# A change to a kernel

A Trainium2 kernel in raw Bass. Each change is traced through the code before it is run; then its result is given, and at the end why.

## The inputs

From the reference program:

~~~python
D_MODEL = 1024
BATCH = 1
SEQ = 512
DEPTH = 2
DEC_BATCH = 8
DEC_SEQ = 4
PAST_LEN = 2048
PAGE_SIZE = 128
D_MIX = D_MODEL
H_A = 4
DK_A = 128
DV_A = 128
CONV_W = 4
DELTA_CHUNK = 64
H_B = 4
HD_B = 64
DILATED = ((128, 1), (512, 4), (2048, 16))
MAX_WINDOW = 2048
WIN_STEPS = 128
BLK = 128
H_C = 4
DC = 32
DV_C = 2 * DC
NUM_BUCKETS = 32
REL_MAX_DIST = 2048
H_BIAS = H_B + H_C
D_FF = 2816
EPS = 1e-6
A_QK = H_A * DK_A
A_V = H_A * DV_A
A_CONV_CH = 2 * A_QK + A_V
A_Z = A_V
B_W = H_B * HD_B
C_QK = H_C * 2 * DC
C_V = H_C * DV_C
PROJ_SPLITS = (A_CONV_CH, A_CONV_CH + A_Z, A_CONV_CH + A_Z + H_A, A_CONV_CH + A_Z + 2 * H_A,
               A_CONV_CH + A_Z + 2 * H_A + 3 * B_W)
D_IN = PROJ_SPLITS[-1] + 2 * C_QK + C_V
kernel_name = 'hybrid_delta_dilated_diff_decoder_step'
~~~

The reference program's inputs, by name, type and shape:

~~~text
x_prompt: float32 [1, 512, 1024]
x_sample: float32 [8, 4, 1024]
state_delta: float32 [2, 8, 4, 128, 128]
state_conv: float32 [2, 8, 3, 1536]
cache_win_k: float32 [2, 8, 2048, 4, 64]
cache_win_v: float32 [2, 8, 2048, 4, 64]
cache_k: float32 [2, 160, 128, 4, 64]
cache_v: float32 [2, 160, 128, 4, 64]
page_table: int32 [8, 16]
w_in: float32 [2, 1024, 3592]
conv_w: float32 [2, 4, 1536]
a_log: float32 [2, 4]
dt_bias: float32 [2, 4]
a_norm_w: float32 [2, 128]
lambda_q1: float32 [2, 32]
lambda_k1: float32 [2, 32]
lambda_q2: float32 [2, 32]
lambda_k2: float32 [2, 32]
c_norm_w: float32 [2, 64]
rel_bias: float32 [32, 8]
w_out: float32 [2, 1024, 1024]
norm_ffn1: float32 [2, 1024]
w1_gate: float32 [2, 1024, 2816]
w1_up: float32 [2, 1024, 2816]
w1_down: float32 [2, 2816, 1024]
norm_mix: float32 [2, 1024]
norm_ffn2: float32 [2, 1024]
w2_gate: float32 [2, 1024, 2816]
w2_up: float32 [2, 1024, 2816]
w2_down: float32 [2, 2816, 1024]
final_norm: float32 [1024]
~~~

## The kernel

This version passes the check below. Parts that the changes do not touch are left out, as marked.

~~~python
from contextlib import ExitStack
import numpy as np
import concourse.bass as bass
from concourse import mybir
F32 = mybir.dt.float32
I32 = mybir.dt.int32
U32 = mybir.dt.uint32
ACT = mybir.ActivationFunctionType
ALU = mybir.AluOpType
AX = mybir.AxisListType.X
ds = bass.ds
D, DEPTH, FF, EPS = 1024, 2, 2816, 1e-6
SEQ, NB_S, T_S = 512, 8, 4
NS = NB_S * T_S
NT = SEQ + NS
HALF = NT // 2
KD = D // 128
NF = FF // 128
NH, DK, CONV_CH, CONV_W = 4, 128, 1536, 4
D_IN = 3592
BA_COL, BC_COL = 2048, 2056
NZ = 28
PAST, PAGE, PAGES, POOL_PAGES = 2048, 128, 16, 160
U_TAB = 2304
U_MAX = PAST + T_S - 1
NEG = -1.0e30
RING = 4
# ... lines 28 to 30 left out
    at, where = 0, {}
# ... lines 32 to 37 left out
def constant_arrays():
# ... lines 39 to 62 left out
    b4, hh, mm, tt = p // 32, p // 8 % 4, p // 4 % 2, p % 4
# ... lines 64 to 88 left out
    e[32] = np.where(count > 0, np.log(np.maximum(count, 1)), NEG)
    e[33] = np.where(dist >= 0, 0.0, NEG)
    pick = np.zeros((2, 8), np.float32)
    pick[0, :4] = 1.0
# ... lines 93 to 113 stand in the diff
    with ExitStack() as ctx:
        def sb(name, *shape, dt=F32):
            return ctx.enter_context(nc.sbuf_tensor(name, [128, *shape], dt))
        xT = sb("residual", KD, NT)
        hT = sb("normed_or_mixed", KD, NT)
        work = sb("hidden_or_projected", NZ * NT)
        wslot = sb("weight_slots", 2, 2048)
        strips = sb("prompt_bias", 8, SEQ)
# ... lines 122 to 125 left out
        vtok = sb("values_by_token", 5, 512)
# ... lines 127 to 129 left out
        lay_conv = sb("layer_conv", 48)
# ... lines 131 to 139 left out
        ps = ctx.enter_context(nc.psum_tensor("banks", [128, 8, 512], F32))
        flat = ps[:, :, :].rearrange("p b n -> p (b n)")
        def C(name, rows=128):
            lo, hi = where[name]
            return con[0:rows, lo:hi]
        def carve(tensor, start, *shape):
            n = int(np.prod(shape))
            v = tensor[:, start:start + n]
            if len(shape) == 2:
                v = v.rearrange("p (a b) -> p a b", a=shape[0])
            if len(shape) == 3:
                v = v.rearrange("p (a b c) -> p a b c", a=shape[0], b=shape[1])
            return v, start + n
# ... lines 153 to 167 left out
        y_rows, _ = carve(work, 0, 5, D)
# ... lines 169 to 178 left out
        at = 0
        k_rows, at = carve(arena, at, 5, 512)
        conv_tail, at = carve(arena, at, 12, 27)
        conv_out, at = carve(arena, at, CONV_CH)
        conv_in, at = carve(arena, at, CONV_CH)
        xs, at = carve(arena, at, 12, 8, 7)
        cvt, at = carve(arena, at, 2, NT)
        sq, at = carve(arena, at, 2, NT)
        rn, at = carve(arena, at, 2, NT)
        assert at <= 9900
        at = 0
# ... lines 190 to 193 left out
        gc, at = carve(arena, at, 4)
        kde, at = carve(arena, at, 4)
        ecol, at = carve(arena, at, 4)
        bege, at = carve(arena, at, 4)
        assert at <= 9900
        at = 0
        t = {}
        t["st"] = arena[:, 0:4096].rearrange("p (h b v) -> p h b v", h=4, b=8)
        at = 4096
# ... lines 203 to 208 left out
        sgc, at = carve(arena, at, 4)
        skde, at = carve(arena, at, 4)
        secol, at = carve(arena, at, 4)
        sbege, at = carve(arena, at, 4)
        assert at <= 9900
        vblk = carve(work, 0, 8, 128)[0], carve(work, 1024, 8, 128)[0]
        dead = 16 * NT
        c_rows, at = carve(work, 0, RING, 4, 256)
        c_kt, at = carve(work, at, 2, 2, 512)
        c_s, at = carve(work, at, PAST + NS)
        assert at <= dead
        b_rows, at = carve(work, 0, 2, 8, 256)
# ... lines 221 to 226 stand in the diff
        c_mx, start = carve(arena, at, 4)
        c_pt, at = carve(arena, start, 17, 64)
        qc_all, qend = arena[:, at:at + 1152], at + 1152
        b_pt, at = carve(arena, start, 9, 128)
        qb_all, at = arena[:, at:at + 2176], at + 2176
        at = max(qend, at)
        cv_rows, v_end = carve(arena, at, RING, 4, 256)
        bv_rows, v_end2 = carve(arena, at, 2, 8, 256)
        assert max(v_end, v_end2) <= 9900
# ... lines 236 to 248 left out
        p_pt, at = carve(arena, at, 2, 4, 128)
        p_mx, at = carve(arena, at, 2, 8)
# ... lines 251 to 255 left out
        def alone(eng):
            eng.sem_inc(s["passed"], 1)
        def window_block(blk):
            return (128 * blk, 128) if blk < 4 else (512 + 96 * (blk - 4), 96)
        def half(bank, h):
            return ps[:, bank + h, 0:HALF]
        def both(bank):
            return ps[:, bank:bank + 2, 0:HALF]
# ... lines 264 to 270 left out
        def _(sp):
            def ld(dst, src, name, inc=16):
                return sp.dma_start(dst, src).then_inc(s[name], inc)
# ... lines 274 to 294 left out
            for pg in range(4):
                src = bass.AP(tensor=A["page_table"].tensor, offset=pg, ap=[[0, 32], [4, 32]])
# ... lines 297 to 300 left out
            for h in range(8):
                src = bass.AP(tensor=scratch.tensor, offset=h * U_TAB + U_MAX - 384 - 127, ap=[[1, 128], [1, SEQ]])
# ... lines 303 to 310 left out
                   bass.AP(tensor=scratch.tensor, offset=off, ap=[[0, 8], [U_TAB, 4], [1, PAST + T_S]]), "in_rows")
            def load_gate(l, w, f, slot):
                for i, name in enumerate((f"w{w + 1}_gate", f"w{w + 1}_up")):
                    dst = wslot[:, slot, 1024 * i:1024 * i + 1024].rearrange("p (k n) -> p k n", k=KD)
                    src = A[name][ds(l, 1), :, ds(f * 128, 128)].rearrange("l (k p) n -> p (l k) n", p=128)
                    ld(dst, src, f"w_loaded{slot}")
            def load_down(l, w, o, slot):
                dst = wslot[:, slot, 0:11 * 128].rearrange("p (k n) -> p k n", k=11)
                src = A[f"w{w + 1}_down"][ds(l, 1), slot * 1408:slot * 1408 + 1408, ds(o * 128, 128)]
                ld(dst, src.rearrange("l (k p) n -> p (l k) n", p=128), f"w_loaded{slot}", 32)
            def load_wide(l, name, col, slot):
                dst = wslot[:, slot, :].rearrange("p (k n) -> p k n", k=KD)
                src = A[name][ds(l, 1), :, ds(col, 256)].rearrange("l (k p) n -> p (l k) n", p=128)
                ld(dst, src, f"w_loaded{slot}", 32)
            def ffn_loads(l, w):
# ... lines 326 to 332 left out
                with sp.Fori(1, 11) as j:
                    for slot in range(2):
                        sp.wait_ge(s["gu_done"], it * 22 + j * 2 + slot - 1)
                        load_gate(l, w, j * 2 + slot, slot)
                for slot in range(2):
                    sp.wait_ge(s["gu_done"], it * 22 + 21 + slot)
                    load_down(l, w, 0, slot)
                with sp.Fori(1, 8) as o:
                    for slot in range(2):
# ... lines 342 to 353 stand in the diff
                        load_wide(l, "w_in", j * 512 + slot * 256, slot)
                with sp.Fori(4, 7) as j:
                    for slot in range(2):
                        sp.wait_ge(s["proj_done"], l * 28 + 4 * j + 2 * slot - 2)
                        load_wide(l, "w_in", j * 512 + slot * 256 + 8, slot)
                for slot in range(2):
                    sp.wait_ge(s["proj_done"], l * 28 + 26 + 2 * slot)
                    load_wide(l, "w_out", slot * 256, slot)
                sp.wait_ge(s["state_done"], l * 5 + 5)
                for h in range(NH):
                    ld(t["st"][:, h], A["state_delta"][ds(l, 1), :, h].rearrange("l b k v -> k (l b) v"), "st_in")
                def load_window(name, dst, n, slot, sem):
                    rows = A[name][ds(l, 1), ds(n, 1)].rearrange("l b p h d -> (l b p) (h d)")
# ... lines 367 to 385 left out
        def _(gp):
            def st(dst, src, name):
                return gp.dma_start(dst, src).then_inc(s[name], 16)
            with gp.Fori(0, DEPTH) as l:
# ... lines 390 to 403 left out
                def load_chunk(name, n):
                    tag, dst = ("ck", c_rows) if name == "cache_k" else ("cv", cv_rows)
                    gp.wait_ge(s[tag + "_free"], l * 32 + n + 1)
                    alone(gp)
                    rows = A[name].rearrange("l n (k r) h d -> (l n k) (r h d)", r=4)
# ... lines 409 to 438 left out
        def _(pe):
# ... lines 440 to 446 left out
            def turn(out, in_, rows=128):
                return pe.transpose(out, in_, ident[0:rows, 0:rows])
# ... lines 449 to 511 left out
            def project(l):
# ... lines 513 to 533 left out
                for b in range(5):
                    n = 128 if b < 4 else NS
                    a = 2 + 2 * (b % 2)
                    if b >= 2:
                        pe.wait_ge(s["rows_a"], l * 5 + b - 1)
                        pe.wait_ge(s["rows_v"], l * 5 + b - 1)
                    for i, tile in enumerate((18, 19, 20, 21, 24, 25, 26, 27)):
                        mm = turn(ps[0:n, a + i // 4, 128 * (i % 4):128 * (i % 4) + 128], z[:, tile, 128 * b:128 * b + n])
                    mm.then_inc(s["rows_mm"], 1)
                pe.wait_ge(s["conv_tail"], l + 1)
                pe.wait_ge(s["rows_v"], l * 5 + 4)
# ... lines 545 to 555 stand in the diff
                for h in range(2):
                    mm = pe.matmul(half(2 * (u % 2), h), ones, sqb[:, u % 2, h * HALF:(h + 1) * HALF],
                                   start=True, stop=True)
                mm.then_inc(s["gmm"], 1)
            def chunk(l, c):
                it = l * 4 + c
                pe.wait_ge(s["staged"], it + 1)
                for h in range(NH):
                    turn(ps[:, 0, 128 * h:128 * h + 128], m["kc"][:, h, :])
# ... lines 565 to 687 left out
            def group_c(l, g):
                G = l * 2 + g
# ... lines 690 to 714 left out
                mm.then_inc(s["csn"], 1)
                pe.wait_ge(s["comb"], G + 1)
                for blk in range(16):
                    pe.matmul(ps[:, blk // 8, 64 * (blk % 8):64 * (blk % 8) + 64], c_s[:, 128 * blk:128 * blk + 128],
                              comb[:, :], start=True, stop=True)
                pe.matmul(ps[0:NS, 2, 0:64], c_s[:, PAST:PAST + NS], comb[:, :], start=True, stop=True).then_inc(s["cpt_mm"], 1)
                pe.wait_ge(s["cpt_sb"], G + 1)
# ... lines 722 to 737 stand in the diff
                    pe.wait_ge(s["bkt_a"], l * 8 + b + 1)
                    pe.wait_ge(s["bkt_v"], l * 8 + b + 1)
                    for pair in range(2):
                        for i, n in ((0, 512), (1, 384)):
                            mm = pe.matmul(ps[:, i, 0:n], qb_of(b, pair), b_kt[:, b % 2, pair, 512 * i:512 * i + n],
                                           start=b == 0 and pair == 0, stop=b == 7 and pair == 1)
                    mm.then_inc(s["bs_mm"], 1)
                for b in range(NB_S):
# ... lines 746 to 758 left out
                for b in range(NB_S):
                    for pair in range(2):
                        mm = pe.matmul(ps[:, 2, 0:NS], qb_of(b, pair), z[:, 18 + pair, SEQ:NT],
                                       start=b == 0 and pair == 0, stop=b == 7 and pair == 1)
                mm.then_inc(s["bsn"], 1)
                pe.wait_ge(s["bp"], l + 1)
                for blk in range(8):
                    lo, n = window_block(blk)
                    turn(flat[0:n, 128 * blk:128 * blk + 128], b_s[:, lo:lo + n])
                turn(ps[0:NS, 2, 0:128], b_s[:, KEYS_B:KEYS_B + NS]).then_inc(s["bpt_mm"], 1)
# ... lines 769 to 783 stand in the diff
                        pe.wait_ge(s["p_max"], l * 32 + u - 1)
                    for mp in range(maps(u)):
                        tq, tk, lo, n = qk_of(u, mp)
# ... lines 787 to 789 left out
                    mm.then_inc(s["p_mm"], 1)
                def turned(u):
                    pe.wait_ge(s["p_soft"], l * 32 + u + 1)
# ... lines 793 to 814 left out
            def w_out(l):
                pe.wait_ge(s["gdone"], l * 14 + 16)
                for o in range(8):
                    slot = o // 2 % 2
                    pe.wait_ge(s[f"w_loaded{slot}"], (l * 47 + 26 + o // 4 + 1) * 32)
                    if o >= 4:
                        pe.wait_ge(s["x_out"], l * 8 + o - 3)
# ... lines 822 to 825 left out
                                           hT[:, k, h * HALF:(h + 1) * HALF], start=k == 0, stop=k == KD - 1)
                    mm.then_inc(s["out_done"], 1)
            with pe.Fori(0, DEPTH) as l:
# ... lines 829 to 834 stand in the diff
                    with pe.Fori(0, 2) as j:
                        for u in range(2):
                            square_sums(l * 14 + base + j * 2, u, C("ones"), sq)
                with pe.Fori(0, 4) as c:
                    chunk(l, c)
                sample_chunk(l)
                with pe.Fori(0, 2) as j:
                    for u in range(2):
                        square_sums(l * 14 + 8 + j * 2, u, C("ones"), sq2)
                with pe.Fori(0, 2) as g:
# ... lines 845 to 863 left out
        def _(act):
# ... lines 865 to 867 left out
            def copy(out, in_, scale=1.0):
                return act.activation(out, in_, ACT.Copy, scale=scale)
# ... lines 870 to 874 left out
            def norm(n):
                act.wait_ge(s["x_new"], n + 1)
                for k in range(KD):
                    act.activation(hT[:, k, :], xT[:, k, :], ACT.Square).then_inc(s["sq_done"], 1)
                act.wait_ge(s["ssq_done"], n + 1)
                act.activation(tok(gated[:, 0, :]), both(0), ACT.Sqrt, bias=eps, scale=1.0 / D).then_inc(s["rms"], 1)
            def ffn(l, w):
                it = l * 2 + w
                with act.Fori(0, 11) as j:
                    for slot in range(2):
# ... lines 885 to 896 stand in the diff
                act.drain()
                act.activation(spa[:, :, :], spa[:, :, :], ACT.Ln, bias=one).then_inc(s["soft"], 1)
                for b in range(5):
                    n = 128 if b < 4 else NS
                    act.wait_ge(s["rows_mm"], l * 5 + b + 1)
                    a = 3 + 2 * (b % 2)
                    copy(k_rows[0:n, b, 256:512], ps[0:n, a, 0:256])
# ... lines 904 to 914 stand in the diff
                    act.activation(sqb[:, u, :], src(u), ACT.Square).then_inc(s["gsq"], 1)
                for u in range(2):
# ... lines 917 to 924 stand in the diff
                it = l * 4 + c
                act.wait_ge(s["state_done"], l * 5 + c + 1)
                for i, name in enumerate(("qc", "kc", "vc")):
                    last = copy(m[name][:, :, :], z[:, 4 * i:4 * i + 4, ds(c * 128, 128)])
                last.then_inc(s["staged"], 1)
                act.wait_ge(s["dt_arg"], it + 1)
# ... lines 931 to 936 left out
                for h in range(NH):
# ... lines 938 to 940 left out
                    last = copy(m["VB"][:, h, :], ps[:, 1, hs], m["bB"][:, h, 0:1])
# ... lines 942 to 950 left out
            def sample_chunk(l):
                act.wait_ge(s["state_done"], l * 5 + 5)
                for i, name in enumerate(("qc", "kc", "vc")):
                    last = copy(t[name][:, :, :], z[:, 4 * i:4 * i + 4, SEQ:NT])
# ... lines 955 to 961 left out
                for h in range(NH):
# ... lines 963 to 965 left out
                    last = copy(t["VB"][0:NS, h, :], ps[0:NS, 1, hs], t["bB"][0:NS, h, 0:1])
# ... lines 967 to 970 left out
                copy(t["WQ"][:, :, :, 0:4], ps[:, 7, 0:128].rearrange("p (h b t) -> p h b t", h=4, b=8)).then_inc(s["x_act"], 1)
            def group_c(l, g):
                G = l * 2 + g
                for n in range(16):
                    act.wait_ge(s["ck_free"], G * 16 + n + 5)
                    act.wait_ge(s["cs_mm"], G * 16 + n + 1)
                    copy(c_kt[:, n % 2, 0, :], ps[:, 4 + 2 * (n % 2), :]).then_inc(s["kt_a"], 1)
                act.wait_ge(s["c_max"], G + 1)
                act.activation(c_s[:, :], c_s[:, :], ACT.Exp, bias=c_mx[:, 1:2], accum_out=c_mx[:, 2:3]).then_inc(s["c_exp"], 1)
# ... lines 980 to 985 stand in the diff
                    act.wait_ge(s["bs_mm"], l * 8 + b + 1)
                    copy(b_kt[:, b % 2, 0, :], flat[:, 2048:2048 + KEYS_B]).then_inc(s["bkt_a"], 1)
                act.wait_ge(s["b_max"], l + 1)
                act.activation(b_s[:, :], b_s[:, :], ACT.Exp, bias=c_mx[:, 1:2], accum_out=c_mx[:, 2:3]).then_inc(s["b_exp"], 1)
                act.wait_ge(s["bpt_mm"], l + 1)
# ... lines 991 to 996 stand in the diff
                        wid = 128 * (u % 4 + 1)
                        act.wait_ge(s["p_max"], l * 32 + u + 1)
                        for mp in range(maps(u)):
                            row = p_s[:, u % 2, mp, 0:wid]
                            last = act.activation(row, row, ACT.Exp, bias=p_mx[:, u % 2, 2 + mp:3 + mp],
                                                  accum_out=p_mx[:, u % 2, 4 + mp:5 + mp])
                        last.then_inc(s["p_exp"], 1)
# ... lines 1004 to 1042 left out
        def _(dve):
# ... lines 1044 to 1046 left out
            stt = dve.scalar_tensor_tensor
# ... lines 1048 to 1054 left out
            for i in range(2):
                for l in range(DEPTH):
                    last = dve.reduce_sum(small[:, 16 + 2 * i + l:17 + 2 * i + l], lam_prod[:, i, 32 * l:32 * l + 32], AX)
# ... lines 1058 to 1106 left out
            def ffn(l, w):
                it = l * 2 + w
                with dve.Fori(0, 11) as j:
                    for slot in range(2):
                        dve.wait_ge(s["silu"], it * 22 + j * 2 + slot + 1)
                        dst = hidden[:, ds(j * 2 + slot, 1), :].rearrange("p a (h n) -> p (a h) n", h=2)
                        dve.tensor_tensor(dst, tok(gated[:, slot, :]), both(4 * slot + 2), ALU.mult).then_inc(s["gu_free"], 1)
                with dve.Fori(0, 4) as j:
                    for u in range(2):
                        dve.wait_ge(s["down_done"], it * 8 + j * 2 + u + 2)
# ... lines 1117 to 1128 stand in the diff
                dve.drain()
# ... lines 1130 to 1140 stand in the diff
                    a = 2 + 2 * (b % 2)
                    cp(k_rows[0:n, b, 0:256], ps[0:n, a, 0:256])
                    cp(vtok[0:n, b, 0:256], ps[0:n, a, 256:512]).then_inc(s["rows_a"], 1)
                dve.wait_ge(s["soft"], l + 1)
# ... lines 1145 to 1178 stand in the diff
                return ps[:, bank, 0:256].rearrange("p (h n) -> p h n", h=2)
            def chunk(l, c):
                it = l * 4 + c
                cp(m["gB"][:, :, :], over(gdec[:, ds(c, 1), :].rearrange("p a h -> p (a h)"), 128))
                cp(m["bB"][:, :, :], over(beta[:, ds(c, 1), :].rearrange("p a h -> p (a h)"), 128)).then_inc(s["gb"], 1)
                dve.wait_ge(s["decay_mm"], it + 1)
# ... lines 1185 to 1188 left out
                dve.tensor_tensor(kde[:, :], four(2)[:, :, 127], gc[:, :], ALU.subtract).then_inc(s["dt_arg"], 1)
# ... lines 1190 to 1224 left out
                for h in range(NH):
                    last = stt(m["S"][:, h, :], m["S"][:, h, :], m["eG"][:, h, 127:128], ps[:, 4, 128 * h:128 * h + 128],
                               ALU.mult, ALU.add)
                last.then_inc(s["state_done"], 1)
            def sample_chunk(l):
# ... lines 1230 to 1239 left out
                dve.tensor_tensor(skde[q, :], ps[q, 4, 4:8], sgc[q, :], ALU.subtract).then_inc(s["x_dt"], 1)
# ... lines 1241 to 1264 left out
                for h in range(NH):
                    last = t["eG"][:, h, :].rearrange("p (b t) -> p b t", b=8)[:, :, 3]
# ... lines 1267 to 1287 left out
            def group_c(l, g):
                G = l * 2 + g
                scale = 32 ** -0.5
                for pair in range(2):
                    for quad in range(4):
                        h2, mp = quad // 2, quad % 2
                        rows = slice(32 * quad, 32 * quad + 32)
                        off = 128 * pair + (2 * pair + h2) * 8 + mp * 4
                        dst = qc_all.rearrange("p (b x) -> p b x", b=4)[rows, :, off:off + 4]
                        src = z[rows, 22 + pair, ds(g * 16 + SEQ, 16)].rearrange("p (b t) -> p b t", b=4)
                        last = cp(dst, src)
# ... lines 1299 to 1303 left out
                dve.wait_ge(s["csn"], G + 1)
                stt(c_s[:, 0:PAST], flat[:, 0:PAST], scale, bias_c[:, 0:PAST], ALU.mult, ALU.add)
                stt(c_s[:, PAST:PAST + NS], ps[:, 4, 0:NS], scale, bias_cn[:, ds(g, 1), :].rearrange("p a n -> p (a n)"),
                    ALU.mult, ALU.add)
                dve.drain()
                dve.reduce_max(c_mx[:, 0:1], c_s[:, :], AX)
                dve.drain()
                dve.tensor_scalar(c_mx[:, 1:2], c_mx[:, 0:1], -1.0, None, ALU.mult).then_inc(s["c_max"], 1)
                dve.wait_ge(s["c_exp"], G + 1)
# ... lines 1313 to 1324 stand in the diff
                scale = 64 ** -0.5
                dve.memset(qb_all, 0.0)
                dve.drain()
                for pair in range(2):
                    for h2 in range(2):
                        rows = slice(64 * h2, 64 * h2 + 64)
                        off = 128 * pair + (2 * pair + h2) * 4
                        dst = qb_all.rearrange("p (b x) -> p b x", b=8)[rows, :, off:off + 4]
                        last = cp(dst, z[rows, 16 + pair, SEQ:NT].rearrange("p (b t) -> p b t", b=8))
                last.then_inc(s["bq"], 1)
                for b in range(NB_S):
                    dve.wait_ge(s["bk_free"], l * 8 + b + 3)
                    dve.wait_ge(s["bs_mm"], l * 8 + b + 1)
                    cp(b_kt[:, b % 2, 1, :], flat[:, 3072:3072 + KEYS_B]).then_inc(s["bkt_v"], 1)
                dve.wait_ge(s["bsn"], l + 1)
                stt(b_s[:, 0:KEYS_B], flat[:, 0:KEYS_B], scale, bias_b[:, :], ALU.mult, ALU.add)
                stt(b_s[:, KEYS_B:KEYS_B + NS], ps[:, 2, 0:NS], scale, bias_bn[:, :], ALU.mult, ALU.add)
                dve.drain()
                dve.reduce_max(c_mx[:, 0:1], b_s[:, :], AX)
                dve.drain()
                dve.tensor_scalar(c_mx[:, 1:2], c_mx[:, 0:1], -1.0, None, ALU.mult).then_inc(s["b_max"], 1)
                dve.wait_ge(s["b_exp"], l + 1)
# ... lines 1347 to 1358 stand in the diff
                def logits(u):
                    par, wid, n = u % 2, 128 * (u % 4 + 1), maps(u)
                    dve.wait_ge(s["p_mm"], l * 32 + u + 1)
                    if u >= 2:
                        dve.wait_ge(s["ppt_mm"], l * 32 + u - 1)
                    scale = (64 if u < 16 else 32) ** -0.5
                    for mp in range(n):
                        stt(p_s[:, par, mp, 0:wid], ps[:, 2 * par + mp, 0:wid], scale, strips[:, u // 4, SEQ - wid:SEQ],
# ... lines 1367 to 1370 left out
                    dve.tensor_scalar(p_mx[:, par, 2:2 + n], p_mx[:, par, 0:n], -1.0, None, ALU.mult).then_inc(s["p_max"], 1)
                def weights(u):
# ... lines 1373 to 1377 left out
                    last = dve.tensor_scalar(p0, p0, p_mx[:, par, 6:7], None, ALU.mult)
                    if n == 2:
                        dve.tensor_scalar(p_mx[:, par, 5:6], p_mx[:, par, 7:8], lam, -1.0, ALU.mult, ALU.mult)
                        dve.drain()
                        last = stt(p0, p1, p_mx[:, par, 5:6], p0, ALU.mult, ALU.add)
                    last.then_inc(s["p_soft"], 1)
                def result(u):
                    head = u // 4
                    rows = slice(64 * (head % 2), 64 * (head % 2) + 64)
# ... lines 1387 to 1396 left out
            with dve.Fori(0, DEPTH) as l:
# ... lines 1398 to 1400 left out
                cp(lay_rows[:, :], key_rows[:, ds(l, 1), :].rearrange("p l n -> p (l n)"))
                cp(ea, a_log_c[:, ds(l * 4, 4)])
                cp(dtb, dt_c[:, ds(l * 4, 4)])
                cp(lay_ba[:, :, :], all_ba[:, ds(l, 1)].rearrange("p l k n -> p (l k) n"))
                dve.drain()
                dve.tensor_scalar(sign, C("m1"), lam, -1.0, ALU.mult, ALU.mult)
                dve.tensor_tensor(cnorm, lay_norm[:, 25:26], C("oml")[:, ds(l, 1)], ALU.mult)
                dve.drain()
# ... lines 1409 to 1414 stand in the diff
                    for u in range(2):
                        inverse_root(l * 14 + j * 2, u, rn)
                        q = tile_of(z, j * 2 + u)
                        stt(q, q, DK ** -0.5, rn[:, u, :], ALU.mult, ALU.mult).then_inc(s["gdone"], 1)
                with dve.Fori(0, 2) as j:
                    for u in range(2):
                        inverse_root(l * 14 + 4 + j * 2, u, rn)
                        k = tile_of(z, j * 2 + u + 4)
                        dve.tensor_tensor(k, k, rn[:, u, :], ALU.mult).then_inc(s["gdone"], 1)
# ... lines 1424 to 1436 left out
                        dve.tensor_tensor(o, o, tile_of(z, j * 2 + u + 12), ALU.mult).then_inc(s["gdone"], 1)
# ... lines 1438 to 1449 left out
                    dve.tensor_tensor(tok(xT[:, o, :]), tok(xT[:, o, :]), both(2 * (o % 4)), ALU.add).then_inc(s["x_out"], 1)
# ... lines 1451 to 1468 left out
def kernel(**inputs):
# ... lines 1470 to 1474 left out
    given.update(consts=consts, buckets=buckets, pick=pick)
# ... lines 1476 to 1481 left out
    scratch = nc.dram_tensor("bias_tables", (8, U_TAB), F32, kind="Internal").ap()
# ... lines 1483 to 1485 left out
~~~

## The check

Each version is built for the chip and then run in the instruction-level simulator with its race detector on. The run must end, and the outputs must be finite and agree with the reference within bounds. A version can fail by a data race, a semaphore race, a deadlock, NaN or inf, wrong values, a read of memory that it has not written, or a refusal by the build. The simulator fills memory that was never written with NaN and refuses most reads of bytes that still belong to an earlier tile.

## Change 1, to the kernel above

~~~diff
--- before.py
+++ after.py
@@ -93,21 +93,21 @@
     pick[1, 4:] = 1.0
     return c, e, pick
 SIGNALS = (
-    "b_exp", "b_max", "b_out", "ba_mm", "ba_sb", "bege", "bk_free", "bk_in0", "bk_in1", "bkt_a", "bkt_v",
-    "bp", "bpt_mm", "bpt_sb", "bq", "bs_mm", "bsn", "bv_free", "bv_in0", "bv_in1", "c_exp", "c_group_done",
-    "c_max", "ck_free", "ck_in0", "ck_in1", "ck_in2", "ck_in3", "comb", "conv_acc", "conv_done", "conv_in",
-    "conv_in_mm", "conv_rows", "conv_rows_mm", "conv_tail", "cpt_mm", "cpt_sb", "cq", "cs_mm", "csn",
-    "cv_free", "cv_in0", "cv_in1", "cv_in2", "cv_in3", "decay_mm", "delta_out", "down_done", "down_free",
-    "down_half", "dt_arg", "exp_done", "gb", "gdone", "gmm", "gsq", "gsqrt", "gu_done", "gu_free", "h_done",
-    "in_bias", "in_const", "in_lam", "in_pages", "in_rows", "in_strip", "in_vec", "in_x", "kkqk", "kt_a",
-    "kt_v", "kv_done", "lam_exp", "lam_sums", "layer_vecs", "m_mm", "m_sb", "mu_mm", "nw_sb", "o_mm",
-    "out_done", "p_exp", "p_max", "p_mm", "p_out", "p_soft", "passed", "po_mm", "ppt_mm", "ppt_sb", "proj_a",
-    "proj_done", "proj_v", "rms", "rows_a", "rows_mm", "rows_out", "rows_v", "s_mm", "setup_ev", "setup_mm",
-    "silu", "soft", "sq_done", "ssq_done", "st_in", "st_new", "st_out", "staged", "state_done", "t_mm",
-    "t_up", "table_out", "tm_mm", "tokm", "u_up", "vn_mm", "vn_sb", "w_loaded0", "w_loaded1", "w_mm",
-    "x_act", "x_bege", "x_decay", "x_dt", "x_gb", "x_kkqk", "x_lt", "x_m", "x_mu", "x_new", "x_nw", "x_o",
-    "x_out", "x_qe", "x_s", "x_so", "x_t", "x_u", "x_vb", "x_vn", "x_vnsb", "x_w", "x_ws", "y_mm", "y_out",
-    "y_rows",
+    "b_exp", "b_max", "b_out", "b_pv", "b_pv_mm", "ba_mm", "ba_sb", "bege", "bk_free", "bk_in0", "bk_in1",
+    "bkt_a", "bkt_v", "bp", "bpt_mm", "bpt_sb", "bq", "bs_mm", "bsn", "bv_free", "bv_in0", "bv_in1", "c_exp",
+    "c_group_done", "c_max", "c_pv", "c_pv_mm", "ck_free", "ck_in0", "ck_in1", "ck_in2", "ck_in3", "comb",
+    "conv_acc", "conv_done", "conv_in", "conv_in_mm", "conv_rows", "conv_rows_mm", "conv_tail", "cpt_mm",
+    "cpt_sb", "cq", "cs_mm", "csn", "cv_free", "cv_in0", "cv_in1", "cv_in2", "cv_in3", "decay_mm",
+    "delta_out", "down_done", "down_free", "down_half", "dt_arg", "exp_done", "gb", "gdone", "gmm", "gsq",
+    "gsqrt", "gu_done", "gu_free", "h_done", "in_bias", "in_const", "in_lam", "in_pages", "in_rows",
+    "in_strip", "in_vec", "in_x", "kkqk", "kt_a", "kt_v", "kv_done", "lam_exp", "lam_sums", "layer_vecs",
+    "m_mm", "m_sb", "mu_mm", "nw_sb", "o_mm", "out_done", "p_exp", "p_max", "p_mm", "p_out", "p_soft",
+    "passed", "po_mm", "ppt_mm", "ppt_sb", "proj_a", "proj_done", "proj_v", "rms", "rows_a", "rows_mm",
+    "rows_out", "rows_v", "s_mm", "setup_ev", "setup_mm", "silu", "soft", "sq_done", "ssq_done", "st_in",
+    "st_new", "st_out", "staged", "state_done", "t_mm", "t_up", "table_out", "tm_mm", "tokm", "u_up",
+    "vn_mm", "vn_sb", "w_loaded0", "w_loaded1", "w_mm", "x_act", "x_bege", "x_decay", "x_dt", "x_gb",
+    "x_kkqk", "x_lt", "x_m", "x_mu", "x_new", "x_nw", "x_o", "x_out", "x_qe", "x_s", "x_so", "x_t", "x_u",
+    "x_vb", "x_vn", "x_vnsb", "x_w", "x_ws", "y_mm", "y_out", "y_rows",
 )
 def trunk(nc, A, O, scratch):
     where, n_const = columns()
@@ -221,6 +221,8 @@
         b_kt, at = carve(work, at, 2, 2, KEYS_B)
         b_s, at = carve(work, at, KEYS_B + NS)
         assert at <= dead
+        pv_rows, at = carve(work, RING * 1024, 8, 256)
+        assert RING * 1024 == 2 * 8 * 256
         sq2, at = carve(arena, 0, 2, NT)
         rn2, at = carve(arena, at, 2, NT)
         comb, at = carve(arena, at, 64)
@@ -342,12 +344,12 @@
                         sp.wait_ge(s["down_half" if slot == 0 else "down_done"], it * 8 + o + 1)
                         load_down(l, w, o, slot)
             with sp.Fori(0, DEPTH) as l:
+                sp.wait_ge(s["x_new"], l * 3 + 1)
+                ld(conv_in[0:24, :], A["state_conv"][ds(l, 1)].rearrange("l b j c -> (l b j) c"), "conv_in")
                 ffn_loads(l, 0)
                 for slot in range(2):
                     sp.wait_ge(s["down_half" if slot == 0 else "down_done"], l * 16 + 8 + 1)
                     load_wide(l, "w_in", slot * 256, slot)
-                sp.wait_ge(s["x_new"], l * 3 + 2)
-                ld(conv_in[0:24, :], A["state_conv"][ds(l, 1)].rearrange("l b j c -> (l b j) c"), "conv_in")
                 with sp.Fori(1, 4) as j:
                     for slot in range(2):
                         sp.wait_ge(s["proj_done"], l * 28 + 4 * j + 2 * slot - 2)
@@ -545,11 +547,6 @@
                 for c in range(12):
                     mm = turn(ps[0:27, 5 + c // 4, 128 * (c % 4):128 * (c % 4) + 128], conv_tail[:, c, :])
                 mm.then_inc(s["conv_rows_mm"], 1)
-                pe.wait_ge(s["conv_in"], (l + 1) * 16)
-                alone(pe)
-                for c in range(12):
-                    mm = turn(ps[:, 1, 24 * c:24 * c + 24], conv_in[0:24, 128 * c:128 * c + 128], 24)
-                mm.then_inc(s["conv_in_mm"], 1)
             def square_sums(base, u, ones, sqb):
                 pe.wait_ge(s["gsq"], base + u + 1)
                 pe.wait_ge(s["gsqrt"], base + u + 1)
@@ -722,16 +719,21 @@
                 for n in range(16):
                     b, kc = n // 4, n % 4
                     pe.wait_ge(s[f"cv_in{n % RING}"], (G * 4 + n // RING + 1) * 16)
+                    out = ps[0:16, 4 + b // 2, 256 * (b % 2):256 * (b % 2) + 256]
                     if kc == 0:
-                        for pair in range(2):
-                            pe.matmul(ps[:, 4 + pair, 8 * b:8 * b + 8], vtok[0:NS, 4, 256 + 128 * pair:384 + 128 * pair],
-                                      c_pt[0:NS, 16, 16 * b + 8 * pair:16 * b + 8 * pair + 8], start=True, stop=False)
+                        alone(pe)
+                        pe.matmul(out, c_pt[0:NS, 16, 16 * b:16 * b + 16], vtok[0:NS, 4, 256:512], start=True, stop=False)
                     for pg in range(4):
-                        for pair in range(2):
-                            mm = pe.matmul(ps[:, 4 + pair, 8 * b:8 * b + 8], cv_rows[:, n % RING, pg, 128 * pair:128 * pair + 128],
-                                           c_pt[:, 4 * kc + pg, 16 * b + 8 * pair:16 * b + 8 * pair + 8],
-                                           start=False, stop=kc == 3 and pg == 3)
+                        mm = pe.matmul(out, c_pt[:, 4 * kc + pg, 16 * b:16 * b + 16], cv_rows[:, n % RING, pg, :],
+                                       start=False, stop=kc == 3 and pg == 3)
                     mm.then_inc(s["cv_free"], 1)
+                pe.wait_ge(s["c_pv"], G + 1)
+                alone(pe)
+                for b in range(4):
+                    for pair in range(2):
+                        mm = turn(ps[:, 6, 32 * b + 16 * pair:32 * b + 16 * pair + 16],
+                                  pv_rows[0:16, b, 128 * pair:128 * pair + 128], 16)
+                mm.then_inc(s["c_pv_mm"], 1)
             def sample_b(l):
                 pe.wait_ge(s["bq"], l + 1)
                 def scores(b):
@@ -769,15 +771,21 @@
                 pe.wait_ge(s["bpt_sb"], l + 1)
                 for b in range(NB_S):
                     pe.wait_ge(s[f"bv_in{b % 2}"], (l * 4 + b // 2 + 1) * 32)
+                    out = ps[0:16, 4 + b // 2, 256 * (b % 2):256 * (b % 2) + 256]
+                    alone(pe)
+                    pe.matmul(out, b_pt[0:NS, 8, 16 * b:16 * b + 16], vtok[0:NS, 4, 0:256], start=True, stop=False)
+                    for blk in range(8):
+                        n = window_block(blk)[1]
+                        mm = pe.matmul(out, b_pt[0:n, blk, 16 * b:16 * b + 16], bv_rows[0:n, b % 2, blk, :],
+                                       start=False, stop=blk == 7)
+                    mm.then_inc(s["bv_free"], 1)
+                pe.wait_ge(s["b_pv"], l + 1)
+                alone(pe)
+                for b in range(NB_S):
                     for pair in range(2):
-                        pe.matmul(ps[:, 4 + pair, 8 * b:8 * b + 8], vtok[0:NS, 4, 128 * pair:128 * pair + 128],
-                                  b_pt[0:NS, 8, 16 * b + 8 * pair:16 * b + 8 * pair + 8], start=True, stop=False)
-                        for blk in range(8):
-                            n = window_block(blk)[1]
-                            mm = pe.matmul(ps[:, 4 + pair, 8 * b:8 * b + 8], bv_rows[0:n, b % 2, blk, 128 * pair:128 * pair + 128],
-                                           b_pt[0:n, blk, 16 * b + 8 * pair:16 * b + 8 * pair + 8],
-                                           start=False, stop=blk == 7)
-                    mm.then_inc(s["bv_free"], 1)
+                        mm = turn(ps[:, 0, 32 * b + 16 * pair:32 * b + 16 * pair + 16],
+                                  pv_rows[0:16, b, 128 * pair:128 * pair + 128], 16)
+                mm.then_inc(s["b_pv_mm"], 1)
             def prompt(l):
                 def scores(u):
                     if u >= 2:
@@ -829,6 +837,11 @@
                 pe.wait_ge(s["layer_vecs"], l + 1)
                 norm(l * 3)
                 ffn(l, 0)
+                pe.wait_ge(s["conv_in"], (l + 1) * 16)
+                alone(pe)
+                for c in range(12):
+                    mm = turn(ps[:, 6, 24 * c:24 * c + 24], conv_in[0:24, 128 * c:128 * c + 128], 24)
+                mm.then_inc(s["conv_in_mm"], 1)
                 norm(l * 3 + 1)
                 project(l)
                 for base in (0, 4):
@@ -885,12 +898,23 @@
                         act.wait_ge(s["gu_done"], it * 22 + j * 2 + slot + 1)
                         act.wait_ge(s["gu_free"], it * 22 + j * 2 + slot + 1)
                         act.activation(tok(gated[:, slot, :]), both(4 * slot), ACT.Silu).then_inc(s["silu"], 1)
+            def tile_of(v, i):
+                return v[:, ds(i, 1), :].rearrange("p a n -> p (a n)")
             def project(l):
-                with act.Fori(0, 7) as j:
+                def evacuate(j, slot):
+                    act.wait_ge(s["proj_done"], l * 28 + j * 4 + slot * 2 + 1)
+                    dst = z[:, ds(j * 4 + slot * 2, 1), :].rearrange("p a (h n) -> p (a h) n", h=2)
+                    copy(dst, both(4 * slot)).then_inc(s["proj_a"], 1)
+                with act.Fori(0, 3) as j:
                     for slot in range(2):
-                        act.wait_ge(s["proj_done"], l * 28 + j * 4 + slot * 2 + 1)
-                        dst = z[:, ds(j * 4 + slot * 2, 1), :].rearrange("p a (h n) -> p (a h) n", h=2)
-                        copy(dst, both(4 * slot)).then_inc(s["proj_a"], 1)
+                        evacuate(j, slot)
+                        for u in range(2):
+                            act.wait_ge(s["conv_acc"], l * 12 + j * 4 + slot * 2 + u + 1)
+                            act.activation(tile_of(z, j * 4 + slot * 2 + u), cvt[:, u, :], ACT.Silu)\
+                                .then_inc(s["conv_done"], 1)
+                with act.Fori(3, 7) as j:
+                    for slot in range(2):
+                        evacuate(j, slot)
                 act.wait_ge(s["ba_sb"], l + 1)
                 act.activation(beta[:, :, :], ba[:, :, 0:4], ACT.Sigmoid)
                 act.activation(spa[:, :, :], spa[:, :, :], ACT.Exp)
@@ -904,11 +928,6 @@
                     copy(vtok[0:n, b, 256:512], ps[0:n, a, 256:512]).then_inc(s["rows_v"], 1)
                 act.wait_ge(s["conv_rows_mm"], l + 1)
                 copy(conv_out[0:27, :], flat[0:27, 2560:2560 + CONV_CH]).then_inc(s["conv_rows"], 1)
-                with act.Fori(0, 6) as j:
-                    for u in range(2):
-                        act.wait_ge(s["conv_acc"], l * 12 + j * 2 + u + 1)
-                        dst = z[:, ds(j * 2 + u, 1), :].rearrange("p a n -> p (a n)")
-                        act.activation(dst, cvt[:, u, :], ACT.Silu).then_inc(s["conv_done"], 1)
             def squares(base, src, sqb, rnb, scale):
                 for u in range(2):
                     act.wait_ge(s["gmm"], base + u + 1)
@@ -917,8 +936,6 @@
                     act.wait_ge(s["gmm"], base + u + 3)
                     act.wait_ge(s["gdone"], base + u + 1)
                     act.activation(tok(rnb[:, u, :]), both(2 * u), ACT.Sqrt, bias=eps, scale=scale).then_inc(s["gsqrt"], 1)
-            def tile_of(v, i):
-                return v[:, ds(i, 1), :].rearrange("p a n -> p (a n)")
             def two(bank):
                 return ps[:, bank, 0:256].rearrange("p (h n) -> p h n", h=2)
             def chunk(l, c):
@@ -980,6 +997,8 @@
                 act.wait_ge(s["cpt_mm"], G + 1)
                 copy(c_pt[:, 0:16, :], flat[:, 0:1024].rearrange("p (k n) -> p k n", k=16))
                 copy(c_pt[0:NS, 16, :], ps[0:NS, 2, 0:64]).then_inc(s["cpt_sb"], 1)
+                act.wait_ge(s["cv_free"], G * 16 + 20)
+                copy(pv_rows[0:16, 0:4, :], flat[0:16, 2048:3072].rearrange("p (b n) -> p b n", b=4)).then_inc(s["c_pv"], 1)
             def sample_b(l):
                 for b in range(NB_S):
                     act.wait_ge(s["bk_free"], l * 8 + b + 3)
@@ -991,6 +1010,8 @@
                 copy(b_pt[:, 0:4, :], flat[:, 0:512].rearrange("p (k n) -> p k n", k=4))
                 copy(b_pt[0:96, 4:8, :], flat[0:96, 512:1024].rearrange("p (k n) -> p k n", k=4))
                 copy(b_pt[0:NS, 8, :], ps[0:NS, 2, 0:128]).then_inc(s["bpt_sb"], 1)
+                act.wait_ge(s["bv_free"], l * 8 + 10)
+                copy(pv_rows[0:16, :, :], flat[0:16, 2048:4096].rearrange("p (b n) -> p b n", b=8)).then_inc(s["b_pv"], 1)
             def prompt(l):
                 for u in range(33):
                     if u < 32:
@@ -1117,12 +1138,45 @@
                         x = xT[:, ds(j * 2 + u, 1), :].rearrange("p a (h n) -> p (a h) n", h=2)
                         stt(x, both(4 * u), 0.5, x, ALU.mult, ALU.add).then_inc(s["down_free"], 1)
                 dve.drain().then_inc(s["x_new"], 1)
+            def tile_of(v, i):
+                return v[:, ds(i, 1), :].rearrange("p a n -> p (a n)")
             def project(l):
-                with dve.Fori(0, 7) as j:
+                def evacuate(j, slot):
+                    dve.wait_ge(s["proj_done"], l * 28 + j * 4 + slot * 2 + 2)
+                    dst = z[:, ds(j * 4 + slot * 2 + 1, 1), :].rearrange("p a (h n) -> p (a h) n", h=2)
+                    cp(dst, both(4 * slot + 2)).then_inc(s["proj_v"], 1)
+                def convolve(c, u):
+                    zc, acc = tile_of(z, c), cvt[:, u, :]
+                    zs = zc[:, SEQ:NT].rearrange("p (b t) -> p b t", b=8)
+                    acc_s = acc[:, SEQ:NT].rearrange("p (b t) -> p b t", b=8)
+                    xc = xs[:, ds(c, 1), :, :].rearrange("p a b t -> p (a b) t")
+                    tail = conv_tail[:, ds(c, 1), :].rearrange("p a n -> p (a n)")
+                    cp(tail[:, 0:3], zc[:, SEQ - 3:SEQ])
+                    cp(tail[:, 3:27].rearrange("p (b j) -> p b j", b=8), zs[:, :, 1:4])
+                    cp(xc[:, :, 3:7], zs)
+                    dve.wait_ge(s["conv_done"], l * 12 + c + 1)
+                    for tap in (3, 2, 1, 0):
+                        cw = lay_conv[:, ds(c + 12 * tap, 1)]
+                        d = 3 - tap
+                        if tap == 3:
+                            dve.tensor_scalar(acc[:, 0:SEQ], zc[:, 0:SEQ], cw, None, ALU.mult)
+                            dve.drain()
+                            last = dve.tensor_scalar(acc_s, xc[:, :, 3:7], cw, None, ALU.mult)
+                        else:
+                            dve.drain()
+                            stt(acc[:, d:SEQ], zc[:, 0:SEQ - d], cw, acc[:, d:SEQ], ALU.mult, ALU.add)
+                            last = stt(acc_s, xc[:, :, tap:tap + 4], cw, acc_s, ALU.mult, ALU.add)
+                    last.then_inc(s["conv_acc"], 1)
+                with dve.Fori(0, 3) as j:
                     for slot in range(2):
-                        dve.wait_ge(s["proj_done"], l * 28 + j * 4 + slot * 2 + 2)
-                        dst = z[:, ds(j * 4 + slot * 2 + 1, 1), :].rearrange("p a (h n) -> p (a h) n", h=2)
-                        cp(dst, both(4 * slot + 2)).then_inc(s["proj_v"], 1)
+                        evacuate(j, slot)
+                        dve.wait_ge(s["proj_a"], l * 14 + j * 2 + slot + 3)
+                        convolve(j * 4 + slot * 2, 0)
+                        convolve(j * 4 + slot * 2 + 1, 1)
+                with dve.Fori(3, 7) as j:
+                    for slot in range(2):
+                        evacuate(j, slot)
+                dve.drain().then_inc(s["conv_tail"], 1)
                 dve.wait_ge(s["ba_mm"], l + 1)
                 cp(ba[:, 0:4, :], ps[:, 0, 0:32].rearrange("p (b n) -> p b n", b=4))
                 cp(ba[0:NS, 4, :], ps[0:NS, 0, 32:40])
@@ -1130,11 +1184,6 @@
                 dve.tensor_tensor(spb[:, :, :], ba[:, :, 4:8], per_head(dtb, 5), ALU.add)
                 dve.drain()
                 stt(spa[:, :, :], spb[:, :, :], -1.0, spb[:, :, :], ALU.mult, ALU.min).then_inc(s["ba_sb"], 1)
-                dve.wait_ge(s["proj_a"], l * 14 + 16)
-                cp(conv_tail[:, :, 0:3], z[:, 0:12, SEQ - 3:SEQ])
-                cp(conv_tail[:, :, 3:27].rearrange("p c (b j) -> p c b j", b=8),
-                   z[:, 0:12, SEQ:NT].rearrange("p c (b t) -> p c b t", b=8)[:, :, :, 1:4]).then_inc(s["conv_tail"], 1)
-                cp(xs[:, :, :, 3:7], z[:, 0:12, SEQ:NT].rearrange("p c (b t) -> p c b t", b=8))
                 for b in range(5):
                     n = 128 if b < 4 else NS
                     dve.wait_ge(s["rows_mm"], l * 5 + b + 1)
@@ -1145,34 +1194,10 @@
                 stt(spb[:, :, :], spb[:, :, :], 0.0, spa[:, :, :], ALU.max, ALU.add)
                 dve.drain()
                 stt(gdec[:, :, :], spb[:, :, :], -1.0, per_head(ea, 5), ALU.mult, ALU.mult)
-                dve.wait_ge(s["conv_in_mm"], l + 1)
-                cp(xs[:, :, :, 0:3], ps[:, 1, 0:288].rearrange("p (c b j) -> p c b j", c=12, b=8))
-                dve.drain()
-                with dve.Fori(0, 6) as j:
-                    for u in range(2):
-                        c = j * 2 + u
-                        acc = cvt[:, u, :]
-                        acc_s = acc[:, SEQ:NT].rearrange("p (b t) -> p b t", b=8)
-                        zc = z[:, ds(c, 1), :].rearrange("p a n -> p (a n)")
-                        xc = xs[:, ds(c, 1), :, :].rearrange("p a b t -> p (a b) t")
-                        dve.wait_ge(s["conv_done"], l * 12 + j * 2 + u + 1)
-                        for tap in (3, 2, 1, 0):
-                            cw = lay_conv[:, ds(c + 12 * tap, 1)]
-                            d = 3 - tap
-                            if tap == 3:
-                                dve.tensor_scalar(acc[:, 0:SEQ], zc[:, 0:SEQ], cw, None, ALU.mult)
-                                last = dve.tensor_scalar(acc_s, xc[:, :, 3:7], cw, None, ALU.mult)
-                            else:
-                                dve.drain()
-                                stt(acc[:, d:SEQ], zc[:, 0:SEQ - d], cw, acc[:, d:SEQ], ALU.mult, ALU.add)
-                                last = stt(acc_s, xc[:, :, tap:tap + 4], cw, acc_s, ALU.mult, ALU.add)
-                        last.then_inc(s["conv_acc"], 1)
             def inverse_root(base, u, rnb):
                 dve.wait_ge(s["gsqrt"], base + u + 3)
                 dve.reciprocal(rnb[:, u, :], rnb[:, u, :])
                 dve.drain()
-            def tile_of(v, i):
-                return v[:, ds(i, 1), :].rearrange("p a n -> p (a n)")
             def four(bank, n=128):
                 return ps[:, bank, 0:4 * n].rearrange("p (h n) -> p h n", h=4)
             def two(bank):
@@ -1313,12 +1338,13 @@
                 dve.reciprocal(c_mx[:, 3:4], c_mx[:, 2:3])
                 dve.drain()
                 dve.tensor_scalar(comb[:, :], C("comb"), c_mx[:, 3:4], sign, ALU.mult, ALU.mult).then_inc(s["comb"], 1)
-                dve.wait_ge(s["cv_free"], G * 16 + 20)
+                dve.wait_ge(s["c_pv_mm"], G + 1)
                 for pair in range(2):
                     for h2 in range(2):
                         rows = slice(64 * h2, 64 * h2 + 64)
                         dst = hT[rows, 6 + pair, ds(g * 16 + SEQ, 16)].rearrange("p (b t) -> p b t", b=4)
-                        src = ps[rows, 4 + pair, 0:32].rearrange("p (b x) -> p b x", b=4)[:, :, 4 * h2:4 * h2 + 4]
+                        at = 16 * pair + 4 * (2 * pair + h2)
+                        src = ps[rows, 6, 0:128].rearrange("p (b x) -> p b x", b=4)[:, :, at:at + 4]
                         last = cp(dst, src)
                 last.then_inc(s["c_group_done"], 1)
             def sample_b(l):
@@ -1347,12 +1373,13 @@
                 dve.reciprocal(c_mx[:, 3:4], c_mx[:, 2:3])
                 dve.drain()
                 dve.tensor_scalar(b_s[:, :], b_s[:, :], c_mx[:, 3:4], None, ALU.mult).then_inc(s["bp"], 1)
-                dve.wait_ge(s["bv_free"], l * 8 + 10)
+                dve.wait_ge(s["b_pv_mm"], l + 1)
                 for pair in range(2):
                     for h2 in range(2):
                         rows = slice(64 * h2, 64 * h2 + 64)
                         dst = hT[rows, 4 + pair, SEQ:NT].rearrange("p (b t) -> p b t", b=8)
-                        src = ps[rows, 4 + pair, 0:64].rearrange("p (b x) -> p b x", b=8)[:, :, 4 * h2:4 * h2 + 4]
+                        at = 16 * pair + 4 * (2 * pair + h2)
+                        src = ps[rows, 0, 0:256].rearrange("p (b x) -> p b x", b=8)[:, :, at:at + 4]
                         last = cp(dst, src)
                 last.then_inc(s["b_out"], 1)
             def prompt(l):
@@ -1409,6 +1436,8 @@
                 dve.tensor_tensor(sign, sign, C("m0"), ALU.add).then_inc(s["layer_vecs"], 1)
                 norm(l * 3, lay_norm[:, 0:8])
                 ffn(l, 0)
+                dve.wait_ge(s["conv_in_mm"], l + 1)
+                cp(xs[:, :, :, 0:3], ps[:, 6, 0:288].rearrange("p (c b j) -> p c b j", c=12, b=8))
                 norm(l * 3 + 1, lay_norm[:, 8:16])
                 project(l)
                 with dve.Fori(0, 2) as j:
~~~

### Trace

1. The diff, in order.
- SIGNALS gains `b_pv`, `b_pv_mm`, `c_pv`, `c_pv_mm`.
- New `pv_rows` at work 4096:6144.
- SP: the `conv_in` load moves ahead of `ffn_loads(l, 0)`, and its wait drops from `x_new` l*3+2 to l*3+1.
- PE: the conv_in transposes leave the end of `project` (bank 1) and go after `ffn(l, 0)` (bank 6).
- PE: the C and B value matmuls become `[16, 256]` outputs in banks 4+. The result is then transposed into bank 6 (C) or bank 0 (B).
- ACT and DVE: the convolution and its Silu are interleaved into `project` (z, cvt, xs, conv_tail). The old loops after the row copies are removed.
- ACT: new copies into `pv_rows`.
- DVE: sources of the sample outputs become banks 6 and 0. The copy of `xs[..., 0:3]` moves before `norm(l * 3 + 1)`.

2. `pv_rows`. c_rows takes 4*4*256 = 4096 columns, so c_kt is 4096:6144, exactly `pv_rows`. b_rows is also 4096 columns, so `pv_rows` lies inside b_kt (3584 columns). Is a key tile still read when ACT writes? ACT waits `cv_free` G*16+20; those matmuls follow `cs_mm` and the softmax on the in-order PE queue, so the score reads are over. For B, `bv_free` l*8+10 does the same. The next group's c_kt writes wait on `cs_mm` values that PE raises after its `pv_rows` transposes. Closed.

3. Value accumulation. For C, b=0 takes bank 4 columns 0:256 over n=0..3, then b=1 takes 256:512. The second `start=True` clears written bits over the whole bank, as the Trainium skill's PSUM page states, but not data, and group b=0 has already stopped. No two groups are open at once. For B, b=7 gives bank 7, 256:512. ACT reads flat 2048:3072 and 2048:4096, matching.

4. Indices. Row of `out` = 8*pair + 4*h2 + t. The transpose puts it at 32*b + 16*pair + row, with features 128*pair + 64*h2 on partitions. The DVE offset is 16*pair + 4*(2*pair+h2): for pair=1, h2=1 that is 28, i.e. 16 + row 12. Correct for both C (x=32, b=4) and B (x=32, b=8).

5. conv_in. The arena offset is 2560+324+1536 = 4420, ending at 5956. For l=1 the wait is `x_new` >= 4, after layer 0's second ffn. PE waits `conv_in` (l+1)*16 before its transposes. Bank 6 was the up half of slot 1, read by DVE before `gu_free`. DVE copies bank 6 into xs before its own norm, and `project` needs the normed hT from that norm. The setup-time users of the arena are left out.

6. Convolution trips. j=0, slot=0: ACT evacuates tile 0, DVE tile 1. DVE waits `proj_a` l*14+0+0+3; the old final wait l*14+16 after 14 increments implies 2 initial counts, so 3 means tile 0 has landed. j=2, slot=1: wait l*14+8, the sixth evacuation, tile 10. `conv_done` for c=0 asks 1, c=2 asks 3, c=11 asks 12, the same formula as the old loop. ACT waits `conv_acc` c+1 before it overwrites z, and DVE takes the tail before that. `cp(xc[:, :, 3:7], zs)` is read by the acc_s instruction after a drain. Tile 1's DVE write is separated from its read by the drains of `convolve(c, 0)`. No cycle: ACT waits DVE, DVE waits ACT's already issued evacuation.

7. `conv_tail` is now raised by a drain after evacuation, without the old DVE wait on the last `proj_a`. PE writes banks 5 to 7 after it. Bank 5's ACT evacuation precedes `rows_v` l*5+4, which PE also waits on. Banks 6 and 7 are DVE evacuations before the drain. Closed.

8. Waits that left with the removed loops. Old ACT ran 12 Silu steps, each waiting `conv_acc`, between the row copies and `squares`. DVE raised `conv_acc` only after its five row copies, so every `gsq` implied those copies were finished. Which line now holds that order? Row block b=4 has a = 2 + 2*(4%2) = 2. PE fills banks 2 and 3 and raises `rows_mm` l*5+5. DVE reads bank 2: `cp(k_rows[0:n, b, 0:256], ps[0:n, a, 0:256])` and the vtok copy, then `rows_a` l*5+5. ACT reads bank 3.

9. PE onward from there: it waits `conv_tail` l+1 (raised before the row copies) and `rows_v` l*5+4, transposes into banks 5 to 7, then enters `square_sums`. The highest `rows_a` it has waited for is l*5+3 (at b=4), i.e. blocks 0 to 2. `square_sums` with u=1 waits `gsq` and `gsqrt` base+2, then writes `half(2, h)`: banks 2 and 3. `gsqrt` 2 is the initial credit at l=0, since `inverse_root` waits base+u+3.

10. Does `gsq` carry the DVE copy? ACT's path is: `ba_sb` (raised before the row copies), `rows_mm` five times, `conv_rows_mm`, the conv_out copy, then `squares`, which waits only `gmm` base+u+1. No `rows_a`, no `conv_acc` beyond `project`'s early part, which DVE raises before the rows. `gdone` guards only the later Sqrt. So DVE's read of bank 2, partitions 0:32, and PE's write of bank 2 for u=1 have no ordering chain on the printed lines. ACT's main body is left out, but it is unchanged. Timing may well put the DVE copy first, yet no wait says so. The Trainium skill's PSUM page says the hardware neither arbitrates nor stalls two engines on one bank and quadrant.

11. A second place: DVE now reads bank 0 after `b_pv_mm`, while `prompt`'s `scores(0)` writes bank 2*par+mp = 0 with a wait only for u >= 2. Formerly DVE read banks 4 and 5 here. Whether a `b_out` wait stands before the score loop is in left-out lines, so this stays open.

12. Weighing: values, indices and counts agree, and no wait cycle appears. The unordered pair is DVE's last row copy from bank 2 against the square-sum matmul into bank 2, opened by moving the convolution ahead of the rows. It is present on the first layer. The forecast is a race report on PSUM bank 2, with the bank 0 handover to `prompt` as a possible second.

Verdict before the run: it fails with a data race (chance of passing: 17 in 100).

### Result

The version failed with a data race.

~~~text
PsumBankConflict: PSUM bank conflict (core 0): PE WRITE(banks) and the earlier DVE READ(banks) both use PSUM bank 2, partitions 0-31, and nothing orders them: the earlier instruction is DVE instruction #258 and engine PE is only synchronized with DVE instructions through #254.
Prior Instruction I-5504 : DVE TensorCopy out=[dt.float32@values_by_token_set+2048:[[2560, 32], [1, 256]]] in=[dt.float32@banks_set+1280:[[4096, 32], [1, 256]]]  update:S[rows_a]++1
Current Instruction I-1724 :  PE Matmult wait:S[gsqrt]>=R[PE_tmp_1720] out=[dt.float32@banks_set+1024:[[4096, 128], [1, 272]]] in=[dt.float32@arena_set+8260:[[9900, 128], [1, 272]], dt.float32@constants_set+128:[[1865, 128], [1, 128]]] start_tensor_calc=True stop_tensor_calc=True tile_size=(128, 128) tile_position=(0, 0) 
~~~

## Trying a fix

Steps 8 to 10 found this: DVE #258 is the `vtok` copy from bank 2, partitions 0-31, and I-1724 the `half(2, h)` matmul waiting only `gsqrt`. PE needs `rows_a` l*5+5. Whether step 11's bank 0 handover has a `b_out` wait is in left-out lines, so one is supplied too.

~~~diff
--- before.py
+++ after.py
@@ -544,4 +544,5 @@
                     mm.then_inc(s["rows_mm"], 1)
                 pe.wait_ge(s["conv_tail"], l + 1)
+                pe.wait_ge(s["rows_a"], l * 5 + 5)
                 pe.wait_ge(s["rows_v"], l * 5 + 4)
                 for c in range(12):
@@ -788,4 +789,5 @@
                 mm.then_inc(s["b_pv_mm"], 1)
             def prompt(l):
+                pe.wait_ge(s["b_out"], l + 1)
                 def scores(u):
                     if u >= 2:
~~~

DVE raises `rows_a` five times per layer, each after both copies, and its fifth needs only `rows_mm` l*5+5, which PE has already raised, so no cycle forms. `b_out` rises once per layer before DVE enters `prompt`. The remaining risk is a hidden race in the moved convolution, in left-out arena users, or an initial credit on `b_out` that weakens the second wait. The counts close the reported pair, which makes a pass likelier than not. Chance of passing: 77 in 100.

The patched version passed the check.

The run confirms that both waits are reached and that no race is reported; it was not run on a chip. The `rows_a` wait cures the fault. Placed before the `conv_tail` transposes into banks 5 to 7, it gives up their overlap with DVE's last row copies; just before `square_sums` it would keep that. The `b_out` wait is a guess at left-out lines, untested alone, and may only add order. The try says that I-1724 waits only `gsqrt`; that is the wait printed with the instruction, but `square_sums` also waits `gsq` before it. Neither wait covers DVE's last row copies.

## Why change 1 failed

The deciding rule is in the message and in the Trainium skill's PSUM page: two engines on one bank and quadrant need an order. Before the change, the Silu steps between ACT's row copies and `squares` each waited `conv_acc`, raised after DVE's row copies, so `gsq` carried it. On a chip the two accesses would collide if they overlapped in time: the run would end with an error status, and the colliding reader mostly gets wrong data. Whether they overlap there was not tested.

The trace in hindsight. The forecast before the first run was right, and by the real cause; steps 8 to 10 decided it. Step 2 gives one false reason: the next group's first `c_kt` copy waits `cs_mm` (G+1)*16+1, and since the very first copy already asks for 1 before any score matmul can run, that count includes an initial credit and is reached within group G's scores, before the `pv_rows` transposes. The order holds instead by `act.wait_ge(s["ck_free"], G * 16 + n + 5)`, which likely follows the next group's own key transposes on PE's in-order queue. DVE's half of `c_kt` follows DVE's own wait for `c_pv_mm`. So the step's conclusion stands. Recounted and holding: arena 4420 to 5956, `proj_a` l*14+8 for tile 10, and source offset 28.

Step 11's bank 0 doubt rests on left-out lines. The patched version adds `pe.wait_ge(s["b_out"], l + 1)` there, so its pass does not tell whether an order already stood. Step 5 left the setup-time users of the arena open; the check reported no conflict there.

To carry over. When a block of work is moved, list every order its semaphore waits carried for other buffers. Check that each PSUM bank and quadrant that another engine uses next is still ordered after the last access to it, directly or through a chain of waits.
